# A change to a kernel

A Trainium2 kernel in raw Bass. Each change is traced through the code before it is run; then its result is given, and at the end why.

## The inputs

From the reference program:

~~~python
D_MODEL = 2048
BATCH = 1
SEQ = 512
DEPTH = 2
DEC_BATCH = 8
DEC_SEQ = 4
PAST_LEN = 1024
PAGE_SIZE = 128
N_A_LAYERS = DEPTH // 2
N_B_LAYERS = DEPTH - N_A_LAYERS
D_RNN = (D_MODEL * 5) // 4
LRU_BLOCK = 256
N_LRU_BLOCKS = D_RNN // LRU_BLOCK
CONV_W = 4
LRU_C = 8.0
HEAD_DIM = 128
N_HEADS = D_MODEL // HEAD_DIM
KV_HEADS = 4
GROUP = N_HEADS // KV_HEADS
ATT_WIDTH = N_HEADS * HEAD_DIM
KV_WIDTH = KV_HEADS * HEAD_DIM
Q_BLOCK = 128
LOGIT_BIAS_INIT = -8.0
EPS = 1e-6
kernel_name = "yoco_rglru_stickbreaking_step"
~~~

The reference program's inputs, by name, type and shape:

~~~text
x_prompt: float32 [1, 512, 2048]
x_sample: float32 [8, 4, 2048]
cache_k: float32 [80, 128, 4, 128]
cache_v: float32 [80, 128, 4, 128]
state_conv: float32 [8, 1, 3, 2560]
state_h: float32 [8, 1, 2560]
page_table: int32 [8, 8]
g_pre: float32 [2, 2048]
g_post: float32 [2, 2048]
a_w_in: float32 [1, 2048, 5120]
a_conv_w: float32 [1, 4, 2560]
a_conv_b: float32 [1, 2560]
a_w_r: float32 [1, 10, 256, 256]
a_b_r: float32 [1, 2560]
a_w_i: float32 [1, 10, 256, 256]
a_b_i: float32 [1, 2560]
a_lambda: float32 [1, 2560]
a_w_out: float32 [1, 2560, 2048]
kv_norm: float32 [2048]
w_k: float32 [2048, 512]
w_v: float32 [2048, 512]
b_w_in: float32 [1, 2048, 4096]
b_logit: float32 [1, 16]
b_w_out: float32 [1, 2048, 2048]
~~~

## The kernel

This version passes the check below. Parts that the changes do not touch are left out, as marked.

~~~python
from contextlib import ExitStack
import concourse.bass as bass
from concourse import mybir
F32 = mybir.dt.float32
F32R = mybir.dt.float32r
BF16 = mybir.dt.bfloat16
I32 = mybir.dt.int32
ALU = mybir.AluOpType
ACT = mybir.ActivationFunctionType
P = 128
D = 2048
KD = D // P
# ... lines 13 to 16 left out
HALF = TOK // 2
# ... lines 18 to 32 left out
UT = 8
# ... lines 34 to 37 left out
G_PRE0, G_PRE1, G_POST0, G_POST1, G_KV = range(5)
# ... lines 39 to 45 left out
B_FULL, B_SPLIT = KD - 6, 6
# ... lines 47 to 52 left out
E_FULL, E_SPLIT = KD - 6, 6
EH0 = E0 + 2 * E_FULL
H_UNITS = 4 * E_SPLIT
UNITS = EH0 + H_UNITS
# ... lines 57 to 59 left out
SQ3 = B_FULL + 2 * B_SPLIT
SE0 = SD0 + 2 * NKV + 2 * NH
SH0 = SE0 + E_FULL
RESIDUAL_AT = [2 * E_SPLIT + 2 + o * 9 // KD for o in range(KD)]
# ... lines 64 to 66 left out
LAST_PAIRS = E_FULL // 2 - 1
# ... lines 68 to 86 left out
    def done(self, ins):
        ins.then_inc(self.sem, 1)
        self.local += 1
        self.eng.wait_ge(self.sem, self.origin + self.local)
# ... lines 91 to 96 left out
def build(nc, a, out):
    ctx = ExitStack()
    with ctx:
        def sem(name):
            return ctx.enter_context(nc.semaphore(name))
        base = (nc.sbuf_base + 31) // 32 * 32 if isinstance(nc.sbuf_base, int) else 0
        at = [base]
        def sb(name, shape, dt=F32, offset=None):
            size = 2 if dt is BF16 else 4
            for n in shape[1:]:
                size *= n
            if offset is None:
                offset = at[0]
                at[0] += (size + 31) // 32 * 32
# ... lines 111 to 117 stand in the diff
        T, T_AT = sb("T", [P, 12, 572])
        RS, _ = sb("RS", [P, TOK])
        CH, CH_AT = sb("CH", [P, KR, CROWS])
        C8, _ = sb("C8", [P, 2, KR])
        SM, _ = sb("SM", [P, 8, KR])
        GN, _ = sb("GN", [P, KD, 5])
        SO, SO_AT = sb("SO", [P, KR, SCOLS])
        IDN, _ = sb("IDN", [P, P])
        ONE, _ = sb("ONE", [P, P])
        TRI, _ = sb("TRI", [P, 2, P], F32R)
        HIDE, _ = sb("HIDE", [P, 2 * P], BF16)
        IDR, _ = sb("IDR", [P, P], BF16)
        BIAS, _ = sb("BIAS", [P, NH])
        QS, QS_AT = sb("QS", [P, NH * NS + GRP * NT])
        KST, _ = sb("KST", [P, NKV, NS])
        VST, _ = sb("VST", [P, KVW])
        PT, _ = sb("PT", [1, NB * NPAGE], I32)
        KVP = [sb("KVP0", [P, 4, SEQ], F32R, offset=GWS_AT)[0], sb("KVP1", [P, 4, SEQ], F32R, offset=Y_AT + KD * TOK * 4)[0]]
        KPG = [sb("KPG0", [P, 4, KVW], offset=GWS_AT)[0], sb("KPG1", [P, 4, KVW], offset=U_AT + 2 * KD * TOK * 4)[0]]
        VPG, _ = sb("VPG", [P, 4, KVW], offset=U_AT + 2 * KD * TOK * 4 + 4 * KVW * 4)
        KPT, _ = sb("KPT", [P, 4, KVW], offset=Y_AT + KD * TOK * 4)
        WPT, _ = sb("WPT", [P, 2, SEQ], offset=GW_AT)
        RUN, _ = sb("RUN", [P, SEQ], offset=CH_AT)
        NEW, _ = sb("NEW", [P, KR * SCOLS], offset=SO_AT)
        YO, _ = sb("YO", [P, 3, D], offset=U_AT)
        YO0, _ = sb("YO0", [P, 2, D], offset=U_AT + 2 * KD * TOK * 4)
        RAW2, _ = sb("RAW2", [P, 2, UT, P], offset=GWS_AT)
        WS2, _ = sb("WS2", [P, 2, UT, P], F32R, offset=Y_AT + KD * TOK * 4)
        WS3, _ = sb("WS3", [P, 2, UT, P], F32R, offset=T_AT + 8 * 572 * 4)
        WSX, _ = sb("WSX", [P, 2, 2, UT, P], F32R, offset=U_AT + 32 * TOK * 4)
        NRM, _ = sb("NRM", [P, TOK], offset=U_AT + 32 * TOK * 4)
        XT, _ = sb("XT", [P, 3, 2, KQ, HALF], F32R, offset=Y_AT + 4 * TOK * 4)
        SUMS, _ = sb("SUMS", [P, 4, KQ, P], offset=Y_AT + 16 * TOK * 4)
        WSS, _ = sb("WSS", [P, 2, 2, KQ, P], F32R, offset=U_AT + 36 * TOK * 4)
        SNAP, _ = sb("SNAP", [P, 4, HALF], offset=QS_AT)
        XD0, _ = sb("XD0", [P, 2, KQ, HALF], offset=Y_AT + 16 * TOK * 4)
        XD1, _ = sb("XD1", [P, 2, KQ, HALF], offset=U_AT + 36 * TOK * 4)
# ... lines 155 to 160 stand in the diff
        DEPS, _ = sb("DEPS", [P, 1])
        SSQ, _ = sb("SSQ", [P, 4, 5])
        RT, _ = sb("RT", [P, 5, 5])
        xin, _ = sb("xin", [P, 5, D], offset=Y_AT)
        prow, _ = sb("prow", [CROWS, RNN], offset=GW_AT)
        grow, _ = sb("grow", [5, D], offset=U_AT + 20 * TOK * 4)
        srow, _ = sb("srow", [SCOLS, RNN], offset=GW_AT)
        PS = ctx.enter_context(nc.psum_tensor("PS", [P, 2, 2, 512], F32))
        Z = ctx.enter_context(nc.psum_tensor("Z", [P, 2, 2, 512], F32))
        xT = nc.dram_tensor("scratch_x", (KD, P, TOK), F32, kind="Internal").ap()
        x1T = nc.dram_tensor("scratch_x1", (KD, P, TOK), F32, kind="Internal").ap()
# ... lines 172 to 175 left out
        x_back = [sem(f"x_back{n}") for n in range(4)]
        x_back2 = [sem(f"x_back2{n}") for n in range(4)]
# ... lines 178 to 218 left out
        y_sum = sem("y_sum")
# ... lines 220 to 258 left out
        w_low = sem("w_low")
        unit_done = sem("unit_done")
        strip_out = sem("strip_out")
# ... lines 262 to 270 left out
        x_sq = sem("x_sq")
        sq_sum = sem("sq_sum")
# ... lines 273 to 328 left out
        def halves(ap):
            return ap.rearrange("p (a n) -> p a n", a=2)
        HALF_COLS = (0, P, HALF - P)
        def half(h):
            return slice(h * HALF, (h + 1) * HALF)
# ... lines 334 to 339 stand in the diff
        def b_tiles(v):
            return B_TILES[v % 3] if v < BH_UNITS else UT
        def pair(i, q):
            return 8 * i + 4 * q, 2 * (i - 1) + q
        def last_pair(e):
# ... lines 345 to 349 left out
        def c_bank(q, j, h):
            return (PS[:, 0] if j == 0 else (PS, Z)[q][:, 1])[:, h, 0:HALF]
        A_BANK = Z[:, 0, 0, 0:HALF]
        def gate_bank(n, i):
            return Z[:, n % 2] if i == 0 else (PS[:, 1], Z[:, 0], PS[:, 1], Z[:, 0] if i == NBLK - 1 else PS[:, 0])[n]
        def y_at(kt):
            return Y_GROUP[kt // 4] + kt % 4
        def half_raw(v):
            return (raw, RAW2)[v // 2 % 2][:, v % 2]
# ... lines 359 to 378 left out
        def _(sp):
# ... lines 380 to 387 left out
            def load_unit(m, slot, src, tiles=UT, reused=True):
                if reused:
                    sp.wait_ge(w_low, m - 1)
                sp.dma_start(raw[:, slot, 0:tiles, :], src).then_inc(unit_in[slot], 16)
# ... lines 392 to 432 left out
            sp.dma_start(BIAS[:], a["b_logit"].to_broadcast([P, NH])).then_inc(bias_in, 16)
# ... lines 434 to 449 left out
            def reload(h, o):
# ... lines 451 to 453 left out
                sp.dma_start(T[:, o % 4, half(h)], xT[o][:, half(h)]).then_inc((x_back, x_back2)[h][o % 4], 16)
# ... lines 455 to 466 left out
            def load_half_b(v):
                if v < 2:
                    sp.wait_ge(w_low, BH0 + v - 1)
                elif v < 4:
                    sp.wait_ge(state_out, 64)
                else:
                    sp.wait_ge(w_low, BH0 + v - 3)
# ... lines 474 to 490 left out
            for o in range(KD):
                sp.wait_ge(x1_sum[0], o + 1)
                sp.wait_ge(x1_sum[1], o + 1)
                sp.dma_start(x1T[o], Y[:, o, :]).then_inc(x1_kept, 16)
# ... lines 495 to 542 left out
            def load_last_pair(e):
                m, p, done = last_pair(e)
                for u in range(2):
                    for s in range(2):
                        if u:
                            sp.wait_ge(w_sum, s_base(p) + 4 - s)
                        col = (2 + 2 * e + s) * P
# ... lines 550 to 563 stand in the diff
                if v >= 4:
                    sp.wait_ge(w_low, EH0 + v - 3)
                elif v < 2:
                    sp.wait_ge(w_low, EH0 + v - 1)
                else:
                    sp.wait_ge(s_done, 3 * (PAIRS + LAST_PAIRS))
# ... lines 570 to 581 stand in the diff
                cols = slice(n * SEQ, (n + 1) * SEQ)
                sp.dma_start(y_p[0].rearrange("(t p) d -> p t d", p=P)[:, 2:4, cols], YO[:, 0:2, cols]).then_inc(stored, 16)
                sp.dma_start(y_s[:, cols], YO[0:NS, 2, cols]).then_inc(stored, 16)
            sp.wait_ge(stored, 128)
            sp.wait_ge(state_out, 64)
# ... lines 587 to 590 left out
        def _(pool):
# ... lines 592 to 611 left out
            def fold(of, m, slot, gain):
                pool.wait_ge(unit_in[slot], of * 8 + 16 * (m // 2 + 1 - RING2))
                g = GN[:, slot * UT:(slot + 1) * UT, gain:gain + 1].to_broadcast([P, UT, P])
                pool.tensor_tensor(raw[:, slot], raw[:, slot], g, ALU.mult).then_inc(w_fold, 1)
            def fold_first(n):
# ... lines 617 to 621 left out
                g = GN[:, n % 2 * UT:(n % 2 + 1) * UT, G_KV:G_KV + 1].to_broadcast([P, UT, P])
                pool.tensor_tensor(half_raw(v), half_raw(v), g, ALU.mult).then_inc(w_fold, 1)
            def add_square(n, par, norm_no, first):
                pool.wait_ge(x_sq, n + 1)
                sq = T[:, 4 + par, 0:TOK]
                if first:
                    if norm_no:
                        if norm_no == 1:
                            pool.wait_ge(ms_done, 1)
                        else:
                            pool.wait_ge(sq_sum, SQ3)
                    ins = pool.tensor_copy(T[:, 6, 0:TOK], sq)
                else:
                    pool.wait_ge(sq_sum, n)
                    ins = pool.tensor_tensor(T[:, 6, 0:TOK], T[:, 6, 0:TOK], sq, ALU.add)
# ... lines 637 to 654 left out
            def add_half_square(hs):
                cols = half(hs // B_SPLIT)
                pool.wait_ge(x_sq, B_FULL + hs + 1)
                pool.wait_ge(sq_sum, B_FULL + hs)
                pool.tensor_tensor(T[:, 6, cols], T[:, 6, cols], T[:, 4 + hs % 2, cols], ALU.add).then_inc(sq_sum, 1)
            for hs in range(2 * B_SPLIT - 2):
                if hs != B_SPLIT - 1:
                    add_half_square(hs)
# ... lines 663 to 692 left out
            for n in range(2):
                add_square(SQ3 + n, n, 3, n == 0)
            with pool.Fori(1, E_FULL // 2) as i:
                for n in range(2):
                    add_square(i * 2 + (SQ3 + n), n, 3, False)
# ... lines 698 to 701 left out
            for hs in range(2 * E_SPLIT):
                if hs % E_SPLIT == E_SPLIT - 1:
                    continue
                n = SQ3 + E_FULL + hs
                cols = half(hs // E_SPLIT)
                pool.wait_ge(x_sq, n + 1)
                pool.wait_ge(sq_sum, n)
                pool.tensor_tensor(T[:, 6, cols], T[:, 6, cols], T[:, 4 + hs % 2, cols], ALU.add).then_inc(sq_sum, 1)
# ... lines 710 to 712 left out
        def _(pe):
# ... lines 714 to 722 left out
            def unit(m, slot, s, tiles, hi_of, lo_of, first, last, wait_tile=None, at_tile=None):
                pe.wait_ge(w_low, m + 1)
# ... lines 725 to 731 left out
                ins.then_inc(unit_done, 1)
# ... lines 733 to 758 left out
            def first_tile(kt, strips=(0, 1)):
# ... lines 760 to 763 left out
                for s in strips:
                    if kt % UT == 0:
                        pe.wait_ge(w_low, 2 * (kt // UT) + s + 1)
                    ins = two_halves(PS[:, s], w[:, s, 0, kt % UT, :], w[:, s, 1, kt % UT, :], kt, KD + kt, kt == 0, kt == KD - 1)
                    if kt % UT == UT - 1:
                        ins.then_inc(unit_done, 1)
# ... lines 770 to 813 left out
            def two_strips(i, q):
                m, p = pair(i, q)
                pe.wait_ge(w_low, m + 1)
# ... lines 817 to 830 left out
                pe.wait_ge(w_low, m + 2)
# ... lines 832 to 835 left out
                pe.wait_ge(w_low, m + 3)
# ... lines 837 to 840 left out
                straight(0, q, 0, range(KQ, UT), False, False).then_inc(unit_done, 1)
                pe.wait_ge(s_low, DIFFS + 4 * p + 4)
                product(c_bank(q, 0, 1), s_of(0), x_of(KQ, 1), False, True, s_done)
                pe.wait_ge(w_low, m + 4)
                pe.wait_ge(p5_out, p + 1)
                straight(1, q, 1, range(UT), False, True).then_inc(unit_done, 1)
# ... lines 847 to 910 left out
            def half_unit_b(v):
                hs, o, h = b_strip(v)
                u = v % 3
                pe.wait_ge(w_low, BH0 + v + 1)
                if u == 0:
                    pe.wait_ge(strip_out, SBH0 + hs - 1)
# ... lines 917 to 921 left out
                ins.then_inc(unit_done, 1)
            def token_sums(z, h, last, squares):
                pe.matmul(z, ONE[:], T[:, 6, half(h)], start=True, stop=False, skip_group_check=True)
                pe.wait_ge(x_sq, squares)
# ... lines 926 to 950 left out
            pe.wait_ge(w_low, D0 + 1)
# ... lines 952 to 954 left out
            pe.wait_ge(w_low, D0 + 3)
            for kt in range(UT):
                first_head(0, kt, 1)
            for s in range(2):
                if s:
                    pe.wait_ge(w_low, D0 + 4)
# ... lines 961 to 965 left out
            for kt in range(KD):
                for s in range(2):
# ... lines 968 to 970 left out
                    if kt % UT == UT - 1:
                        ins.then_inc(unit_done, 1)
# ... lines 973 to 1178 left out
            def first_half(u, h, at_tile=None):
                pe.wait_ge(w_low, E0 + u + 1)
# ... lines 1181 to 1186 left out
                for c in range(UT):
# ... lines 1188 to 1191 left out
                    ins = three_pass(PS[:, 0, h, 0:HALF], WS[:, u, 0, c, :], WS[:, u, 1, c, :], U[:, x_hi(kt), cols],
                                     U[:, x_lo(kt), cols], kt == 0, kt == KD - 1)
                if h == 1:
                    ins.then_inc(unit_done, 1)
# ... lines 1196 to 1212 left out
            def last_strips(e):
                m, p, done = last_pair(e)
                q = e % 2
                pe.wait_ge(w_low, m + 1)
# ... lines 1217 to 1219 left out
                product(c_bank(q, 0, 0), w_of(0, KQ), x_of(KQ, 0), True, False, unit_done)
# ... lines 1221 to 1224 left out
                pe.wait_ge(w_low, m + 2)
                product(c_bank(q, 1, 0), w_of(1, KQ), xe_of(2), True, False, unit_done)
# ... lines 1227 to 1229 left out
                pe.wait_ge(w_low, m + 3)
# ... lines 1231 to 1234 left out
                straight(0, q, 0, range(KQ, UT), False, False).then_inc(unit_done, 1)
                pe.wait_ge(s_low, s_base(p) + 4)
                product(c_bank(q, 0, 1), e_of(0), x_of(KQ, 1), False, True, s_done)
                pe.wait_ge(w_low, m + 4)
                pe.wait_ge(p5_out, p + 1)
                straight(1, q, 1, range(UT), False, True).then_inc(unit_done, 1)
            for e in range(LAST_PAIRS):
                last_strips(e)
            def half_unit(v):
                hs, o, h = split_strip(v)
                u = v % 2
                pe.wait_ge(w_low, EH0 + v + 1)
                if u == 0:
                    pe.wait_ge(strip_out, SH0 + hs - 1)
                parts = half_parts(v)
                for c in range(UT):
                    kt = u * UT + c
                    ins = three_pass(PS[:, o % 2, h, 0:HALF], parts[:, 0, c, :], parts[:, 1, c, :],
                                     U[:, x_hi(kt), half(h)], U[:, x_lo(kt), half(h)], kt == 0, kt == KD - 1)
                ins.then_inc(unit_done, 1)
            def half_sums(h):
                if h == 1:
                    pe.wait_ge(y_sum, 1)
                pe.wait_ge(sq_sum, SQ3 + E_FULL + E_SPLIT * (h + 1) - 1)
# ... lines 1259 to 1265 stand in the diff
                    c = (2 * h + t) * P
                    ins = pe.transpose(Z[:, 1, o % 2, t * P:(t + 1) * P], Y[:, o, c:c + P], IDN[:])
                if h == 1:
                    ins = pe.transpose(Z[0:NS, 0, o % 2, 0:P], Y[:, o, SEQ:TOK], IDN[:])
                ins.then_inc(yt_done, 1)
            for v in range(H_UNITS):
                half_unit(v)
                if v == 2 * E_SPLIT:
# ... lines 1274 to 1278 left out
            for o in range(KD):
                if RESIDUAL_AT[o] + 2 >= H_UNITS:
# ... lines 1281 to 1284 left out
        def _(act):
            def high(m, slot, n, tiles=UT, done=None, folded=False):
                act.wait_ge(unit_done, m - 1 if done is None else done)
# ... lines 1288 to 1291 left out
                nc.scalar.activation(WS[:, slot, 0, 0:tiles, :], raw[:, slot, 0:tiles, :], ACT.Copy).then_inc(w_high, 1)
# ... lines 1293 to 1296 left out
            def root2():
                for h in range(2):
                    act.wait_ge(x1_squares[h], KD)
                seed(3, halves(RS[:]), Z[:, 0, :, 0:HALF])
# ... lines 1301 to 1304 left out
            def square_x(c, t):
# ... lines 1306 to 1309 left out
                nc.scalar.activation(T[0:rows, 4 + n % 2, 0:4 * P], xin[0:rows, t, c * 4 * P:(c + 1) * 4 * P], ACT.Square,
                                     accum_out=SSQ[0:rows, c, t:t + 1]).then_inc(ssq_done, 1)
            def x_split(f):
                act.wait_ge(x_out, f + 1)
                nc.scalar.activation(U[:, f, :], T[:, f % 4, 0:TOK], ACT.Copy,
                                     scale=GN[:, f, G_PRE0:G_PRE0 + 1]).then_inc(x_high, 1)
            def first_split(m):
                if m < 4:
                    act.wait_ge(unit_in[m % 2], 16 * (m // 2 + 1))
                    nc.scalar.activation((WS, WSX)[m // 2][:, m % 2, 0], raw[:, m % 2], ACT.Copy).then_inc(w_high, 1)
# ... lines 1320 to 1355 left out
            def chain_square(i):
                for j in range(2):
                    act.wait_ge(decay, i * 4 + 3 + j)
                    nc.scalar.activation(T[:, 10 + j, 0:TOK], T[:, 4 + j, 0:TOK], ACT.Square).then_inc(a_square, 1)
# ... lines 1360 to 1363 left out
            def sigmoid_gate(i, j):
                act.wait_ge(strip_out, i * 4 + (3 + j))
                nc.scalar.activation(T[:, j, SW:SW + TOK], Y[:, (2 * i + j) % 4, :], ACT.Sigmoid).then_inc(sg_ready, 1)
            def y_split(kt):
# ... lines 1368 to 1373 left out
                elif kt < 2 + KD:
                    act.wait_ge(unit_done, A_UNITS)
                else:
                    act.wait_ge(gates_done, 4 * NBLK)
                nc.scalar.activation(U[:, y_slot(kt, 0), :], Y[:, y_at(kt), :], ACT.Copy).then_inc(y_high, 1)
            def y_back(n):
                act.dma_start(Y[:, Y_GROUP[n]:Y_GROUP[n] + 4, :], yT[4 * n:4 * n + 4].rearrange("t p n -> p t n")).then_inc(into_y[n], 16)
            def y_store(i):
                act.wait_ge(y_done, 2 * i + 2)
                act.dma_start(yT[2 * i:2 * i + 2].rearrange("t p n -> p t n"), Y[:, 2 * i % 4:2 * i % 4 + 2, :]).then_inc(y_kept, 16)
# ... lines 1384 to 1386 left out
            def first_sum(m, p):
                act.wait_ge(unit_done, m)
                sum_high(p, 1, WS[:, 1, 0, 0:KQ, :])
            def second_half(m):
                act.wait_ge(unit_done, m)
                act.wait_ge(unit_in[1], loads(m))
                nc.scalar.activation(WS[:, 1, 0, KQ:UT, :], raw[:, 1, KQ:UT, :], ACT.Copy).then_inc(w_high, 1)
# ... lines 1394 to 1414 left out
            def x_scaled(kt):
                act.wait_ge(into_y[kt // 4], 48)
                nc.scalar.activation(XX[:, kt, :], XX[:, kt, :], ACT.Copy, scale=GN[:, kt, G_PRE0:G_PRE0 + 1]).then_inc(x_high, 1)
# ... lines 1418 to 1420 left out
            def keep(p, n):
                nc.scalar.activation(SNAP[:, n], A_BANK, ACT.Copy).then_inc(snap, 1)
# ... lines 1423 to 1438 left out
            def first_block():
# ... lines 1440 to 1450 left out
                act.wait_ge(unit_done, 7)
# ... lines 1452 to 1560 left out
            def square(n, par, src):
                if not isinstance(n, int) or n >= 2:
                    act.wait_ge(sq_sum, n - 1)
                nc.scalar.activation(T[:, 4 + par, 0:TOK], src, ACT.Square).then_inc(x_sq, 1)
            def pair_b(i, first):
                for n in range(6):
# ... lines 1567 to 1573 left out
                            y_split(kt)
                    if n == (5 if first else 4):
                        act.wait_ge(strip_out, i * 2 + (SB0 + 1))
                        square(i * 2, 0, y_one(Y[:, bass.ds(i * 2, 1), :]))
# ... lines 1578 to 1583 stand in the diff
                if v < 2:
                    act.wait_ge(unit_done, BH0 + v - 1)
                elif v >= 4:
                    act.wait_ge(unit_done, BH0 + v - 3)
                if v >= BH_UNITS:
# ... lines 1589 to 1594 left out
            def half_square_b(hs):
                o, h = b_strip(3 * hs)[1:]
                act.wait_ge(strip_out, SBH0 + hs + 1)
                act.wait_ge(sq_sum, B_FULL + hs - 1)
                nc.scalar.activation(T[:, 4 + hs % 2, half(h)], Y[:, o, half(h)], ACT.Square).then_inc(x_sq, 1)
            def first_root(h):
                act.wait_ge(sq_sum, B_FULL + B_SPLIT * (h + 1))
                seed(1 + h, RS[:, half(h)], Z[:, 1, 1, 0:HALF])
            def x1_split(h, o):
                act.wait_ge(x1_sum[h], o + 1)
                nc.scalar.activation(U[:, o, half(h)], Y[:, o, half(h)], ACT.Copy).then_inc(x1_high[h], 1)
# ... lines 1606 to 1609 left out
                nc.scalar.activation(T[:, 4 + o % 2, half(h)], Y[:, o, half(h)], ACT.Square).then_inc(x1_sq[h], 1)
# ... lines 1611 to 1625 left out
            for o in range(KD):
                x1_split(1, o)
                if o in (UT - 2, UT):
# ... lines 1629 to 1631 left out
                    nc.scalar.activation(T[:, 6 + which, half(0)], PS[:, which, 0, 0:HALF], ACT.Copy)
                if o == UT + 1:
                    high(D0 + 4, 0, 0, done=D0 + 1, folded=True)
            for which in range(2):
                act.wait_ge(unit_done, D0 + 3 + which)
                act.wait_ge(sq_sum, SQ3)
                nc.scalar.activation(T[:, 6 + which, half(1)], PS[:, which, 1, 0:HALF], ACT.Copy).then_inc(strip_out, 1)
# ... lines 1639 to 1687 left out
            def k_split(k):
                if k == 0:
                    act.wait_ge(kv_scaled, 1)
                    act.wait_ge(w_low, D0 + 4)
# ... lines 1692 to 1702 left out
            def gate_sigmoid(i, k, g):
# ... lines 1704 to 1707 left out
                src = T[:, 6, 0:TOK] if g else Y[:, k * GRP, :]
                nc.scalar.activation(T[:, 8, 0:TOK], src, ACT.Sigmoid).then_inc(sgb_ready, 1)
                if n < NH - 1:
                    act.preload_act_table_set("natural_log_exp_and_others")
# ... lines 1712 to 1757 left out
            def y2_split(o):
                act.wait_ge(unit_done, E0 - 1 if o < UT else E0)
                act.wait_ge(silu_done, GATES.index((o // GRP, o % GRP)) + 1)
                nc.scalar.activation(U[:, o, 0:SEQ], Y[:, o, 0:SEQ], ACT.Copy).then_inc(y2_high, 1)
            act.wait_ge(bias_in, 16)
            for n in range(4, D_UNITS):
# ... lines 1764 to 1784 left out
                if n == FIRST_STEP:
                    act.preload_act_table_set("natural_log_exp_and_others")
# ... lines 1787 to 1814 left out
                if n == D_UNITS - 1:
                    for o in range(4, UT):
                        y2_split(o)
                    act.preload_act_table_set("sigmoid_and_others")
                if kind == "gate" and j >= 1:
                    gate_sigmoid(n // 2 - 1, k, g)
            for j in range(D_UNITS - PAGES_AT - 2, NHALF):
                weight_copy(event(j))
            gate_sigmoid(D_UNITS // 2 - 1, NKV - 1, GRP - 1)
            high(E0 + 1, 1, (E0 + 1) // 2 - RING2)
            for o in range(UT, KD):
# ... lines 1826 to 1831 stand in the diff
                act.wait_ge(w_sum, s_base(PAIRS) - DIFFS + n + 1)
                nc.scalar.activation(to, (XD0, XDE)[n // 2][:, n % 2], ACT.Copy).then_inc(s_high, 1)
            high(E0 + 2, 0, (E0 + 2) // 2 - RING2)
            act.wait_ge(y2_new, 1)
# ... lines 1836 to 1841 left out
            def square_of(o):
                act.wait_ge(strip_out, SE0 + o + 1)
                square(SQ3 + o, o % 2, Y[:, o, :])
# ... lines 1845 to 1862 left out
                act.wait_ge(strip_out, done)
                keep(p, 2)
                high(m + 4, 0, (m + 4) // 2 - RING2)
            for e in range(LAST_PAIRS):
                last_strips(e)
# ... lines 1868 to 1876 stand in the diff
            def stage(h, o):
                act.wait_ge(yt_done, KD * h + o + 1)
                cols = slice(o * P, (o + 1) * P)
                if h == 1:
                    nc.scalar.activation(YO[0:NS, 2, cols], Z[0:NS, 0, o % 2, 0:P], ACT.Copy)
                nc.scalar.activation((YO0, YO)[h][:, 0:2, cols], Z[:, 1, o % 2, 0:2 * P].rearrange("p (t n) -> p t n", t=2),
                                     ACT.Copy).then_inc(yt_out, 1)
            def half_high(v):
                if v >= 4:
                    act.wait_ge(unit_done, EH0 + v - 3)
                elif v < 2:
                    act.wait_ge(unit_done, EH0 + v - 1)
# ... lines 1889 to 1892 left out
                else:
                    act.wait_ge(unit_in[v % 2], 16 * (EH0 // 2 - RING2 + v // 4 + 1))
                nc.scalar.activation(half_parts(v)[:, 0], half_raw(v), ACT.Copy).then_inc(w_high, 1)
            half_high(1)
            square_of(E_FULL - 1)
            for v in range(H_UNITS):
                if v + 2 < H_UNITS:
# ... lines 1900 to 1902 left out
                if v == 2 * E_SPLIT + 1:
# ... lines 1904 to 1907 left out
            half_square(2 * E_SPLIT - 1)
            half_root(1)
            for o in range(KD):
                if RESIDUAL_AT[o] + 3 >= H_UNITS:
# ... lines 1912 to 1915 left out
        def _(dve):
            steps = Steps(dve, dve_step)
            V = nc.vector
            def low(m, slot, tiles=UT):
                dve.wait_ge(w_high, m + 1)
                V.tensor_tensor(WS[:, slot, 1, 0:tiles, :], raw[:, slot, 0:tiles, :],
                                WS[:, slot, 0, 0:tiles, :].bitcast(F32), ALU.subtract).then_inc(w_low, 1)
            V.memset(SSQ[:], 0.0).then_inc(ssq_clear, 1)
            dve.wait_ge(rows_t, 1)
            rows = PS[:, 1, 0, 0:5 * KD].rearrange("p (t c) -> p t c", c=5)
            V.tensor_copy(GN[:, :, 0:1], rows[:, :, 0:1])
            V.tensor_scalar(GN[:, :, 1:5], rows[:, :, 1:5], ROOT_D, None, ALU.mult).then_inc(rows_c, 1)
            def refine(n, r, t, total):
                dve.wait_ge(ms_root, n)
                ins = V.scalar_tensor_tensor(t, total, D * EPS, r, ALU.add, ALU.mult)
# ... lines 1931 to 1936 left out
                steps.done(V.scalar_tensor_tensor(r, t, 1.5, r, ALU.add, ALU.mult))
            def first_rest(m):
                dve.wait_ge(w_high, m + 1)
                ws = (WS, WSX)[m // 2 % 2] if m < 4 else WS
                V.tensor_tensor(ws[:, m % 2, 1], raw[:, m % 2], ws[:, m % 2, 0].bitcast(F32), ALU.subtract).then_inc(w_low, 1)
# ... lines 1942 to 1952 left out
            def x_rest(f):
                dve.wait_ge(x_high, f + 1)
                V.scalar_tensor_tensor(U[:, KD + f, :], T[:, f % 4, 0:TOK], GN[:, f, G_PRE0:G_PRE0 + 1],
                                       U[:, f, :].bitcast(F32), ALU.mult, ALU.subtract).then_inc(x_low, 1)
            ms, y, r, t = (RT[:, n, :] for n in range(4))
            for f in range(KD):
# ... lines 1959 to 1966 left out
                if f == KD - 2:
                    dve.wait_ge(ssq_done, 20)
                    steps.done(V.tensor_tensor(SSQ[:, 0:2, :], SSQ[:, 0:2, :], SSQ[:, 2:4, :], ALU.add))
                    steps.done(V.tensor_tensor(ms, SSQ[:, 0, :], SSQ[:, 1, :], ALU.add))
                    V.tensor_scalar(ms, ms, 1.0 / D, EPS, ALU.mult, ALU.add).then_inc(ms_out, 1)
# ... lines 1972 to 1975 left out
            steps.done(V.tensor_scalar(t, t, -0.5, 1.5, ALU.mult, ALU.add))
# ... lines 1977 to 1982 left out
            steps.done(V.tensor_copy(RS[:], z_flat(0)))
# ... lines 1984 to 1986 left out
            def norm2():
                low(D0 + 5, 1)
                refine(4, halves(RS[:]), halves(NRM[:]), Z[:, 0, :, 0:HALF])
            def y_tile(i, j):
                return Y[:, (2 * i + j) % 4, :]
# ... lines 1992 to 1995 left out
            def branch_half(i, j, h, c):
                xp = T[:, j, :]
                if h == 0:
                    V.tensor_tensor(xp[:, SW:SW + HALF], c, RS[:, 0:HALF], ALU.mult)
                    return
                V.tensor_tensor(xp[:, SW + HALF:XPS], c[:, 0:SEQ - HALF], RS[:, HALF:SEQ], ALU.mult)
                V.tensor_tensor(sequences(xp)[:, :, SW:SW + NT], c[:, SEQ - HALF:HALF].rearrange("p (b t) -> p b t", t=NT),
                                RS[:, SEQ:TOK].rearrange("p (b t) -> p b t", t=NT), ALU.mult).then_inc(strip_out, 1)
# ... lines 2004 to 2009 left out
            def first_strip_low(i, q):
                m, p = pair(i, q)
                dve.wait_ge(unit_done, m + 3)
# ... lines 2013 to 2022 left out
            def second_strip(i, q):
                m, p = pair(i, q)
                dve.wait_ge(unit_done, m + 4)
# ... lines 2026 to 2033 left out
            def p5_sum(p, q):
                dve.wait_ge(snap, 3 * p + 2)
                dve.wait_ge(p_done, 2 * p + 2)
                V.tensor_tensor(SNAP[:, 1], SNAP[:, 1], c_bank(q, 1, 1), ALU.add).then_inc(p5_out, 1)
# ... lines 2038 to 2041 left out
            def weight_sums(m, p):
# ... lines 2043 to 2046 left out
                V.tensor_tensor(SUMS[:, 0], a21, a22, ALU.add).then_inc(w_sum, 1)
# ... lines 2048 to 2052 left out
            def second_weights(m, p):
                sum_low(p, 1, WS[:, 1, :, 0:KQ, :])
                dve.wait_ge(w_high, m + 2)
                V.tensor_tensor(WS[:, 1, 1, KQ:UT, :], raw[:, 1, KQ:UT, :], WS[:, 1, 0, KQ:UT, :].bitcast(F32),
                                ALU.subtract).then_inc(w_low, 1)
# ... lines 2058 to 2071 left out
            def first_strip(j):
                dve.wait_ge(unit_done, 3 + j)
                branch_half(0, j, 0, PS[:, j, 0, 0:HALF])
                branch_half(0, j, 1, PS[:, j, 1, 0:HALF])
            def out_gate(i, j):
                dve.wait_ge(unit_done, 4 + 2 * (j + 1))
                V.tensor_tensor(halves(y_tile(i, j)), PS[:, j % 2, :, 0:HALF], halves(RS[:]), ALU.mult).then_inc(strip_out, 1)
# ... lines 2079 to 2085 left out
            def one_minus_a2(i):
                for j in range(2):
                    dve.wait_ge(a_square, i * 2 + (j + 1))
                    q = T[:, 10 + j, 0:TOK]
                    V.scalar_tensor_tensor(q, q, 1.0, T[:, 8 + j, 0:TOK], ALU.add, ALU.mult).then_inc(q_ready, 1)
# ... lines 2091 to 2227 left out
            def out_tile(of, m, n, par):
                dve.wait_ge(unit_done, m)
                V.tensor_copy(halves(y_one(Y[:, bass.ds(of + n, 1), :])), PS[:, par, :, 0:HALF]).then_inc(strip_out, 1)
# ... lines 2231 to 2252 left out
            def half_low_b(v):
                dve.wait_ge(w_high, BH0 + v + 1)
                parts = half_parts(v)[:, :, 0:b_tiles(v)]
                V.tensor_tensor(parts[:, 1], half_raw(v)[:, 0:b_tiles(v)], parts[:, 0].bitcast(F32), ALU.subtract).then_inc(w_low, 1)
            def half_out_b(hs):
                o, h = b_strip(3 * hs)[1:]
                dve.wait_ge(unit_done, BH0 + 3 * hs + 3)
                V.tensor_copy(Y[:, o, half(h)], PS[:, o % 2, h, 0:HALF]).then_inc(strip_out, 1)
            def first_norm(h):
                refine(2 + h, RS[:, half(h)], T[:, 7, half(h)], Z[:, 1, 1, 0:HALF])
            def x1_tile(h, o):
                y = Y[:, o, half(h)]
                steps.done(V.scalar_tensor_tensor(y, y, GN[:, o, G_POST0:G_POST0 + 1], RS[:, half(h)], ALU.mult, ALU.mult))
                dve.wait_ge((x_back, x_back2)[h][o % 4], 16 * (o // 4 + 1))
                V.tensor_tensor(y, y, T[:, o % 4, half(h)], ALU.add).then_inc(x1_sum[h], 1)
            def x1_rest(h, o):
                dve.wait_ge(x1_high[h], o + 1)
                V.tensor_tensor(U[:, KD + o, half(h)], Y[:, o, half(h)], U[:, o, half(h)].bitcast(F32), ALU.subtract).then_inc(x1_low[h], 1)
# ... lines 2271 to 2297 left out
            for which in range(2):
                dve.wait_ge(strip_out, SD0 + 1 + which)
                V.tensor_tensor(T[:, 6 + which, 0:TOK], T[:, 6 + which, 0:TOK], RS[:], ALU.mult).then_inc(kv_scaled, 1)
# ... lines 2301 to 2303 left out
            def softplus(k, g, s):
# ... lines 2305 to 2308 left out
                V.scalar_tensor_tensor(T[:, 2, q], T[:, 0, q], 0.0, T[:, 1, q], ALU.max, ALU.add).then_inc(sp_ready, 1)
# ... lines 2310 to 2332 left out
            def strip(i):
                kind, k, g = STRIPS[i]
                ps = PS[:, i % 2]
                dve.wait_ge(unit_done, D0 + 2 * i + 2)
                if kind == "q":
# ... lines 2338 to 2340 left out
                    V.tensor_tensor(qs, ps[:, 1, SEQ - HALF:HALF].rearrange("p (b t) -> p b t", t=NT),
                                    RS[:, SEQ:TOK].rearrange("p (b t) -> p b t", t=NT), ALU.mult).then_inc(strip_out, 1)
# ... lines 2343 to 2352 left out
                V.tensor_tensor(halves(to), ps[:, :, 0:HALF], halves(RS[:]), ALU.mult).then_inc(strip_out, 1)
# ... lines 2354 to 2401 left out
            def new_logits():
# ... lines 2403 to 2406 left out
                V.tensor_scalar(new_z, SC[:, 0:NS], SCALE, LBIAS, ALU.mult, ALU.add).then_inc(d_zout, 1)
# ... lines 2408 to 2425 left out
            def logits(j):
# ... lines 2427 to 2429 left out
                V.tensor_scalar(DZ[j % 2], SC, SCALE, LBIAS, ALU.mult, ALU.add).then_inc(d_zout, 1)
            def run_sums(j):
# ... lines 2432 to 2439 left out
                V.tensor_tensor_scan(DI[j % 2][:, ::-1], RUN[:, ::-1], DL[j % 2][:, ::-1], 0.0, ALU.mult, ALU.add).then_inc(d_scan, 1)
                dve.wait_ge(d_scan, j + 1)
                V.tensor_tensor(DZ[j % 2], DZ[j % 2], DI[j % 2], ALU.subtract).then_inc(d_arg, 1)
            def y2_rest(o):
                dve.wait_ge(y2_high, o + 1)
                V.tensor_tensor(U[:, KD + o, 0:SEQ], Y[:, o, 0:SEQ], U[:, o, 0:SEQ].bitcast(F32), ALU.subtract).then_inc(y2_low, 1)
# ... lines 2446 to 2500 left out
            for h in range(2):
                dve.wait_ge(silu_done, NH)
                dve.wait_ge(d_turned, h + 1)
                for k in range(NKV):
                    n0 = SEQ + 4 * h * NT
                    y = Y[:, k * GRP:(k + 1) * GRP, n0:n0 + 4 * NT].rearrange("p g (b t) -> p g b t", t=NT)
# ... lines 2507 to 2511 left out
            V.tensor_tensor(U[:, KD:2 * KD, SEQ:TOK], Y[:, 0:KD, SEQ:TOK], U[:, 0:KD, SEQ:TOK].bitcast(F32),
# ... lines 2513 to 2519 left out
            def first_half_out(e):
                m, p, done = last_pair(e)
                dve.wait_ge(unit_done, m + 3)
                dve.wait_ge(snap, 3 * p + 1)
                V.tensor_tensor(Y[:, 2 + 2 * e, half(0)], SNAP[:, 0], c_bank(e % 2, 0, 0), ALU.add)
            def second_half_out(e):
                m, p, done = last_pair(e)
                dve.wait_ge(s_done, 3 * p + 3)
                V.tensor_tensor(Y[:, 2 + 2 * e, half(1)], SNAP[:, 1], c_bank(e % 2, 0, 1), ALU.add).then_inc(strip_out, 1)
            def other_strip_out(e):
                m, p, done = last_pair(e)
                dve.wait_ge(unit_done, m + 4)
                dve.wait_ge(snap, 3 * p + 3)
                V.tensor_tensor(Y[:, 3 + 2 * e, half(0)], SNAP[:, 2], c_bank(e % 2, 1, 0), ALU.add)
                V.tensor_tensor(Y[:, 3 + 2 * e, half(1)], SNAP[:, 2], c_bank(e % 2, 1, 1), ALU.add).then_inc(strip_out, 1)
# ... lines 2535 to 2553 left out
            last_difference(0, XD0[:, 0], Y[:, 0:KQ, half(1)], Y[:, 0:KQ, half(0)])
            last_difference(1, XD0[:, 1], Y[:, KQ:UT, half(1)], XD0[:, 0])
            last_difference(2, XDE[:, 0], Y[:, KQ:UT, half(0)], XD0[:, 1])
# ... lines 2557 to 2559 left out
            last_difference(3, XDE[:, 1], Y[:, KQ:UT, half(1)], Y[:, 0:KQ, half(1)])
            last_difference_low(2, XTE[2])
            out_tile(0, E0 + 2, 0, 0)
            low(E0 + 4, 0)
            last_difference_low(3, XTE[1])
            weight_sums(E0 + 4, PAIRS)
            for e in range(LAST_PAIRS):
                last_strips(e)
# ... lines 2568 to 2582 stand in the diff
                V.tensor_tensor(parts[:, 1], half_raw(v), parts[:, 0].bitcast(F32), ALU.subtract).then_inc(w_low, 1)
            half_low(1)
            for v in range(H_UNITS):
                if v + 2 < H_UNITS:
                    half_low(v + 2)
                if v and v % 2 == 0:
                    half_out(v // 2 - 1)
                if v == 2 * E_SPLIT + 1:
# ... lines 2591 to 2601 stand in the diff
_OUTS = [(1, SEQ, D), (NB, NT, D), (1, 1, SW, RNN), (1, 1, RNN), (1, SEQ, NKV, DH), (1, SEQ, NKV, DH),
         (NB, 1, SW, RNN), (NB, 1, RNN), (NB, NT, NKV, DH), (NB, NT, NKV, DH)]
def kernel(**inputs):
    import numpy as _np
    import concourse.bacc as _bacc
# ... lines 2607 to 2619 left out
~~~

## The check

Each version is built for the chip and then run in the instruction-level simulator with its race detector on. The run must end, and the outputs must be finite and agree with the reference within bounds. A version can fail by a data race, a semaphore race, a deadlock, NaN or inf, wrong values, a read of memory that it has not written, or a refusal by the build. The simulator fills memory that was never written with NaN and refuses most reads of bytes that still belong to an earlier tile. The race detector takes semaphore waits and drains, with what follows from them, as order. Queue order serves between TensorE's matmuls and transposes, except in the row-tile case below; on another engine it does not order a compute instruction's write after an earlier compute instruction's read, whatever the distance. It also counts as data races, when nothing orders them, two engines on one PSUM bank and 32-partition quadrant, reads included; two matmuls from different row tiles of one tiling mode into one bank and quadrant; and two Pool instructions in which different Q7 cores both read or both write the same 16 partitions, the cores being counted from each operand's start partition. A wait on an engine's compute instruction covers its earlier compute instructions. Most reads of SBUF or PSUM bytes last written under another tensor's name are refused, padding included.

## Change 1, to the kernel above

~~~diff
--- before.py
+++ after.py
@@ -111,7 +111,7 @@
             return nc.alloc_sbuf_tensor_at(name, list(shape), dt, offset=offset), offset
         U, U_AT = sb("U", [P, 40, TOK], F32R)
         Y, Y_AT = sb("Y", [P, KR, TOK])
-        raw, _ = sb("raw", [P, 2, UT, P])
+        raw, RAW_AT = sb("raw", [P, 2, UT, P])
         WS, _ = sb("WS", [P, 2, 2, UT, P], F32R)
         GW, GW_AT = sb("GW", [P, 2, 2, BLK])
         GWS, GWS_AT = sb("GWS", [P, 2, 2, 2, BLK], F32R)
@@ -155,6 +155,7 @@
         WSE, _ = sb("WSE", [P, 2, 2, KQ, P], F32R, offset=GWS_AT)
         XTE = [sb(f"XTE{n}", [P, 2, KQ, HALF], F32R, offset=at_)[0] for n, at_ in
                enumerate((U_AT + 32 * TOK * 4, Y_AT + 10 * TOK * 4, U_AT + 36 * TOK * 4, T_AT))]
+        XR, _ = sb("XR", [P, 4, HALF], offset=RAW_AT)
         XDE, _ = sb("XDE", [P, 2, KQ, HALF], offset=T_AT + 8 * 572 * 4)
         WARM, _ = sb("WARM", [P, 1])
         XX, _ = sb("XX", [P, UT, TOK], offset=Y_AT + 8 * TOK * 4)
@@ -334,6 +335,8 @@
         def split_strip(v):
             hs = v // 2
             return hs, E_FULL + hs % E_SPLIT, hs // E_SPLIT
+        def residual_place(g):
+            return (T[:, 0:4, half(1)], T[:, 0:4, half(0)], SNAP[:], XR[:])[g]
         def b_strip(v):
             hs = v // 3
             return hs, B_FULL + hs % B_SPLIT, hs // B_SPLIT
@@ -550,14 +553,16 @@
                         load_unit(m + 2 * u + s, s, w_out_b[:, u * UT:(u + 1) * UT, col:col + P])
             for e in range(LAST_PAIRS):
                 load_last_pair(e)
-            def reload_half(h, o):
-                n = KD * h + o
+            def reload_half(o):
                 sp.wait_ge(x1_kept, 16 * KD)
-                if n >= 4:
-                    sp.wait_ge(y_sum, n - 3)
+                if o >= 4:
+                    sp.wait_ge(y_sum, o - 3)
                 else:
                     sp.wait_ge(d_out, 1)
-                sp.dma_start(T[:, o % 4, half(h)], x1T[o][:, half(h)]).then_inc(x_back[o % 4], 16)
+                sp.dma_start(T[:, o % 4, half(0)], x1T[o][:, half(0)]).then_inc(x_back[o % 4], 16)
+            def reload_second(g):
+                sp.dma_start(residual_place(g), x1T[4 * g:4 * g + 4][:, :, half(1)].rearrange("t p n -> p t n"))\
+                    .then_inc(x_back2[g], 16)
             for v in range(H_UNITS):
                 hs, o, h = split_strip(v)
                 u = v % 2
@@ -570,12 +575,17 @@
                 sp.dma_start(half_raw(v), w_out_b[:, u * UT:(u + 1) * UT, o * P:(o + 1) * P])                    .then_inc((unit_in, half_in)[v // 2 % 2][u], 16)
                 if v == 2 * E_SPLIT:
                     for r in range(4):
-                        reload_half(0, r)
+                        reload_half(r)
+                    reload_second(0)
+                    sp.wait_ge(strip_out, SH0)
+                    reload_second(2)
                 for r in range(4, KD):
                     if min(RESIDUAL_AT[r - 4] + 4, H_UNITS - 1) == v:
-                        reload_half(0, r)
-            for o in range(KD):
-                reload_half(1, o)
+                        reload_half(r)
+            sp.wait_ge(w_low, EH0 + H_UNITS - 2)
+            reload_second(3)
+            sp.wait_ge(y_sum, KD)
+            reload_second(1)
             y_p, y_s = out[0], out[1].rearrange("b t d -> (b t) d")
             for n in range(4):
                 sp.wait_ge(yt_out, KD + 4 * n + 4)
@@ -1259,7 +1269,7 @@
                 token_sums(Z[:, 0, 1, 0:HALF], h, (2 * E_SPLIT - 1) % 2, SQ3 + E_FULL + E_SPLIT * (h + 1))
             def turn_out(h, o):
                 n = KD * h + o
-                pe.wait_ge(y_sum, n + 1)
+                pe.wait_ge(y_sum, KD + o // 2 + 1 if h else o + 1)
                 if n >= 2:
                     pe.wait_ge(yt_out, n - 1)
                 for t in range(2):
@@ -1578,6 +1588,7 @@
                 act.wait_ge(strip_out, i * 2 + (SB0 + 2))
                 square(i * 2 + 1, 1, y_one(Y[:, bass.ds(i * 2 + 1, 1), :]))
             pair_b(0, True)
+            act.preload_act_table_set("natural_log_exp_and_others")
             with act.Fori(1, B_FULL // 2) as i:
                 pair_b(i, False)
             def half_high_b(v):
@@ -1826,6 +1837,7 @@
                 y2_split(o)
                 if o == 10:
                     sums_copy(1)
+            act.preload_act_table_set("natural_log_exp_and_others")
             act.wait_ge(d_out, 1)
             nc.scalar.activation(U[:, 0:KD, SEQ:TOK], Y[:, 0:KD, SEQ:TOK], ACT.Copy).then_inc(y2_new_high, 1)
             def last_difference_high(n, to):
@@ -1868,9 +1880,13 @@
             square_of(E_FULL - 2)
             def half_square(hs):
                 o, h = split_strip(2 * hs)[1:]
-                act.wait_ge(strip_out, SH0 + hs + 1)
+                if h:
+                    act.wait_ge(unit_done, EH0 + 2 * hs + 2)
+                else:
+                    act.wait_ge(strip_out, SH0 + hs + 1)
                 act.wait_ge(sq_sum, SQ3 + E_FULL + hs - 1)
-                nc.scalar.activation(T[:, 4 + hs % 2, half(h)], Y[:, o, half(h)], ACT.Square).then_inc(x_sq, 1)
+                of = PS[:, o % 2, h, 0:HALF] if h else Y[:, o, half(h)]
+                nc.scalar.activation(T[:, 4 + hs % 2, half(h)], of, ACT.Square).then_inc(x_sq, 1)
             def half_root(h):
                 act.wait_ge(sq_sum, SQ3 + E_FULL + E_SPLIT * (h + 1))
                 seed(4 + h, RS[:, half(h)], Z[:, 0, 1, 0:HALF])
@@ -2568,15 +2584,30 @@
             other_strip_out(LAST_PAIRS - 1)
             def half_out(hs):
                 o, h = split_strip(2 * hs)[1:]
-                dve.wait_ge(unit_done, EH0 + 2 * hs + 2)
-                V.tensor_copy(Y[:, o, half(h)], PS[:, o % 2, h, 0:HALF]).then_inc(strip_out, 1)
+                if h:
+                    dve.wait_ge(x_sq, SQ3 + E_FULL + hs + 1)
+                    V.tensor_scalar(Y[:, o, half(1)], PS[:, o % 2, 1, 0:HALF], GN[:, o, G_POST1:G_POST1 + 1], None,
+                                    ALU.mult).then_inc(strip_out, 1)
+                else:
+                    dve.wait_ge(unit_done, EH0 + 2 * hs + 2)
+                    V.tensor_copy(Y[:, o, half(0)], PS[:, o % 2, 0, 0:HALF]).then_inc(strip_out, 1)
+            def weighted(o):
+                dve.wait_ge(x_sq, SQ3 + o + 1)
+                V.tensor_scalar(Y[:, o, half(1)], Y[:, o, half(1)], GN[:, o, G_POST1:G_POST1 + 1], None, ALU.mult)
             def half_norm(h):
                 refine(5 + h, RS[:, half(h)], T[:, 7, half(h)], Z[:, 0, 1, 0:HALF])
-            def half_residual(h, o):
-                y = Y[:, o, half(h)]
-                steps.done(V.scalar_tensor_tensor(y, y, GN[:, o, G_POST1:G_POST1 + 1], RS[:, half(h)], ALU.mult, ALU.mult))
-                dve.wait_ge(x_back[o % 4], 16 * (5 + 4 * h + o // 4))
-                V.tensor_tensor(y, y, T[:, o % 4, half(h)], ALU.add).then_inc(y_sum, 1)
+            def half_residual(o):
+                y = Y[:, o, half(0)]
+                steps.done(V.scalar_tensor_tensor(y, y, GN[:, o, G_POST1:G_POST1 + 1], RS[:, half(0)], ALU.mult, ALU.mult))
+                dve.wait_ge(x_back[o % 4], 16 * (5 + o // 4))
+                V.tensor_tensor(y, y, T[:, o % 4, half(0)], ALU.add).then_inc(y_sum, 1)
+            def second_residual(o):
+                g, c = divmod(o, 4)
+                y = Y[:, o:o + 2, half(1)]
+                steps.done(V.tensor_tensor(y, y, RS[:, half(1)].rearrange("p (o n) -> p o n", o=1).to_broadcast([P, 2, HALF]), ALU.mult))
+                if c == 0:
+                    dve.wait_ge(x_back2[g], 16 * 5)
+                V.tensor_tensor(y, y, residual_place(g)[:, c:c + 2], ALU.add).then_inc(y_sum, 1)
             def half_low(v):
                 dve.wait_ge(w_high, EH0 + v + 1)
                 parts = half_parts(v)
@@ -2591,11 +2622,13 @@
                     half_norm(0)
                 for o in range(KD):
                     if RESIDUAL_AT[o] == v:
-                        half_residual(0, o)
+                        half_residual(o)
+                if 1 <= v <= E_FULL:
+                    weighted(v - 1)
             half_out(2 * E_SPLIT - 1)
             half_norm(1)
-            for o in range(KD):
-                half_residual(1, o)
+            for o in range(0, KD, 2):
+                second_residual(o)
 _INS = ["x_prompt", "x_sample", "cache_k", "cache_v", "state_conv", "state_h", "page_table", "g_pre", "g_post",
         "a_w_in", "a_conv_w", "a_conv_b", "a_w_r", "a_b_r", "a_w_i", "a_b_i", "a_lambda", "a_w_out", "kv_norm",
         "w_k", "w_v", "b_w_in", "b_logit", "b_w_out"]
~~~

### Trace

1. Hunks in order.
- `raw` now returns `RAW_AT`; new `XR` [P,4,HALF] aliases `raw`.
- `residual_place(g)`: T[0:4] half 1, T[0:4] half 0, SNAP, XR.
- SP: `reload_half` serves half 0 only; `reload_second(g)` loads four x1T strips on `x_back2[g]`. Groups 0 and 2 are issued at v=12, then group 3 after `w_low`, then group 1 after `y_sum`.
- PE: `turn_out` wait for h=1 becomes `KD + o // 2 + 1`.
- ACT: two table preloads added; `half_square` for h=1 reads PS after `unit_done`.
- DVE: `half_out` for h=1 waits on `x_sq` and scales by GN; new `weighted`, `second_residual`; `half_residual` serves half 0.

2. Numbers. KD=16, E_FULL=10, E_SPLIT=6, H_UNITS=24, UT=8. SEQ 512 plus 8×4 sample tokens gives TOK=544, HALF=272, consistent with `c[:, SEQ - HALF:HALF]`. SQ3=22. RESIDUAL_AT = 14,14,15,15,16,16,17,17,18,19,19,20,20,21,21,22.

3. XR size. 4×272×4 = 4352 bytes; `raw` is 2×8×128×4 = 8192 bytes, slot 0 being bytes 0..4095. XR fits and covers slot 0 plus 256 bytes of slot 1. No space is added.

4. Is `raw` still in use when group 3 lands? `half_raw(v)` is `(raw, RAW2)[v // 2 % 2][:, v % 2]`: v=20,21 use raw, v=22,23 use RAW2. Last readers of raw: ACT `half_high(21)` and DVE `half_low(21)`. `half_unit(v)` waits `w_low >= EH0+v+1`, so `half_low(21)` raises w_low to EH0+22 = `EH0 + H_UNITS - 2`, the new wait. `half_low(21)` waits `w_high >= EH0+22`, which covers ACT. The loads into raw for v=20,21 finished before ACT read them. XR is written by the DMA under its own name before `second_residual` reads it, and raw is not read afterwards in the printed lines. Closed by that wait.

5. Group 0 into T[0:4] half 1 at v=12. It follows `reload_half(0..3)`, which wait `x1_kept >= 256` and `d_out >= 1` on the SP sequencer. Columns 272..543 are disjoint from the half-0 loads. Does XTE[3], at T_AT, still get read? It spans 2×KQ×272×4 bytes; with KQ=4 (inferred from `range(KQ, UT)`) that is 8704 bytes, over T rows 0..3 in both halves. Its PE readers are the last pairs, before `half_unit(0)`. At v=12 SP has waited `w_low >= EH0+9`, i.e. `half_low(8)`, which waits `half_high(8)`, which waits `unit_done >= EH0+5`. That covers all earlier PE work and DVE's last-pair work. Ordered.

6. Group 2 into SNAP. Last readers: `other_strip_out(3)` reads SNAP[:,2] and raises `strip_out`. LAST_PAIRS=4; strips o=2..9 come from pairs, and `square_of(o)` waits SE0+o+1, so strip 9 gives SE0+10 = SH0. `sp.wait_ge(strip_out, SH0)` covers that instruction and earlier DVE ones. ACT's `keep` writes are covered through `snap >= 3p+3`. SNAP aliases QS, but the DMA writes under the name SNAP. No conflict.

7. Group 1 into T[0:4] half 0. The last readers are `half_residual(12..15)`; `y_sum >= 16` is the add of o=15. The earlier loads into those bytes were waited through `x_back`. Closed by `sp.wait_ge(y_sum, KD)`.

8. `x_back2` count. In phase B, `x1_tile(1,o)` waits `16*(o//4+1)`: four loads per semaphore, 64. One new DMA makes 80 = `16 * 5`. The Trainium skill, "DMA: Bandwidth & Descriptors", warns that two DMAs in flight on one semaphore can satisfy a wait early; here each group has its own semaphore and the four old loads were long consumed. `x_back` for half 0 stays 80..128. For c=2 the wait at c=0 already held the DVE queue.

9. `y_sum`. 16 increments from half 0, then 8 from `second_residual(0,2,..,14)`, ending at 24. `turn_out(1,o)`: o=0,1 wait 17; o=7 waits 20 (pair 6,7 is the fourth); o=15 waits 24. `half_sums(1)` waits 1. All are reachable and match the writers.

10. PSUM for h=1. PS[:, o%2, 1] is bank 2(o%2)+1. hs=6: o=10, units v=12,13 end at `unit_done` EH0+14 = EH0+2·6+2. ACT squares from PS and raises x_sq to 22+10+6+1 = 39; DVE `half_out(6)` waits exactly 39, so the two readers of the bank are serial, as the Trainium skill, "PSUM — Partial Sum Buffer", requires even for reads. PE reuses the bank at hs=8 after `strip_out >= SH0+7`, which is `half_out(6)` and through it ACT. hs=11: x_sq 44, from `half_square(11)` after the loop. Meanwhile PE writes the other parity's bank. An ACT read of PSUM and a DVE `tensor_scalar` with one PSUM input and an SBUF pointer scalar are legal.

11. Deadlock from the reversed dependency? The ACT call site for `half_square` in the loop is left out (lines 1900 to 1902). `half_square(hs)` needs units to 2hs+1, which need `half_low(2hs+1)`, issued by DVE at v=2hs−1, and `half_out(hs−2)`. DVE reaches `half_out(hs)` at v=2hs+2 just after `half_low(2hs+4)`, which needs `half_high(2hs+4)`. In the passing code `half_square(hs)` waited on `half_out(hs)`, so it sat after `half_high(2hs+4)` on ACT. The next ACT items, `half_high(2hs+5)` and later, come from DVE needs issued after `half_out(hs)` only if the square precedes `half_high(2hs+5)` or that call needs nothing from `half_out(hs)`. `half_high(2hs+5)` waits `unit_done >= EH0+2hs+2` and a load gated by `half_low(2hs+1)`: nothing from `half_out(hs)`. `half_high(2hs+6)` needs unit 2hs+2, gated by `half_out(hs−1)`; also free. `half_high(2hs+8)` would need `half_out(hs)`, but PE-side `half_sums(0)` after v=12 and the `sq_sum` chain point to an earlier square. The `sq_sum >= n−1` wait comes from Pool, which waits only on earlier squares. No cycle in the printed lines.

12. `weighted(o)`, o=0..9 at v=1..10. It rewrites Y[:,o,half 1] after `x_sq >= 23+o`, the full-width square of strip o; o=9 needs 32, `square_of(9)`, issued before ACT's loop. The DVE writer of the strip raised `strip_out`, which ACT waited on, so the read-after-write is ordered. PE reads U, not Y. The difference operands read from Y rows 0..7 were DVE reads before later increments waited through x_sq. `weighted` has no increment, but `refine` ends in `steps.done` before `second_residual` reads; the same covers `half_out(11)`.

13. Values. Old: (y·g)·RS + x1. New: strips 0..9 get g from `weighted`, 10..15 from `half_out`, each once and after the unscaled square; then ·RS broadcast over the middle dimension, then + residual. Group g slot c holds strip 4g+c via `t p n -> p t n`; `[:, c:c+2]` matches o, o+1. `steps.done` orders multiply and add.

14. Preloads. Lines 1711 and 1786 show the call is accepted on ACT; both new ones sit outside `Fori` bodies and touch no buffer. The Trainium skill, "ScalarE: Activation LUTs", states the compiler places a load before any activation needing another set.

15. Weighing. No fault was traced. The riskiest new access is the group-3 DMA over `raw`, closed by `sp.wait_ge(w_low, EH0 + H_UNITS - 2)`; next is the PSUM read pair, closed by `dve.wait_ge(x_sq, SQ3 + E_FULL + hs + 1)`. The version is expected to pass.

Verdict before the run: it passes the check (chance of passing: 80 in 100).

### Result

The version passed the check. It also gave the right result on a Trainium2 chip.

## Why change 1 passed

A near version failed with a data race:

~~~text
PsumBankConflict: PSUM bank conflict (core 0): Activation READ(PS) and the earlier DVE READ(PS) both use PSUM bank 1, partitions 0-31, and nothing orders them: the earlier instruction is DVE instruction #1904 and engine Activation is only synchronized with DVE instructions through #1898.
[cut]
~~~

From that version to this one:

~~~diff
--- before.py
+++ after.py
@@ -1257,6 +1257,4 @@
                 if u == 0:
                     pe.wait_ge(strip_out, SH0 + hs - 1)
-                    if hs >= E_SPLIT + 2:
-                        pe.wait_ge(x_sq, SQ3 + E_FULL + hs - 1)
                 parts = half_parts(v)
                 for c in range(UT):
@@ -2587,9 +2585,10 @@
             def half_out(hs):
                 o, h = split_strip(2 * hs)[1:]
-                dve.wait_ge(unit_done, EH0 + 2 * hs + 2)
                 if h:
+                    dve.wait_ge(x_sq, SQ3 + E_FULL + hs + 1)
                     V.tensor_scalar(Y[:, o, half(1)], PS[:, o % 2, 1, 0:HALF], GN[:, o, G_POST1:G_POST1 + 1], None,
                                     ALU.mult).then_inc(strip_out, 1)
                 else:
+                    dve.wait_ge(unit_done, EH0 + 2 * hs + 2)
                     V.tensor_copy(Y[:, o, half(0)], PS[:, o % 2, 0, 0:HALF]).then_inc(strip_out, 1)
             def weighted(o):
~~~

The weakest place is the new second reader of the output bank. For h=1, ACT's `half_square` now reads `PS[:, o % 2, h, 0:HALF]` after `unit_done`, and DVE's `half_out` reads the same bank. The check counts two engines on one bank and quadrant as a race, reads included. The Trainium skill, "PSUM — Partial Sum Buffer", states that such a pair raises a collision error on trn2 and can return wrong data.

`dve.wait_ge(x_sq, SQ3 + E_FULL + hs + 1)` keeps it right: for hs=6 it waits 22+10+6+1 = 39, the increment of `half_square(6)`, so DVE reads after ACT. The passing kernel had no ACT read there: `half_square` read `Y` after `strip_out`.

In the near version both engines waited on `unit_done >= EH0 + 2 * hs + 2`, ACT on `sq_sum` as well, and nothing ordered the two reads. The message reports an Activation read and an earlier DVE read of PS in bank 1; likely `half_square(6)` and `half_out(6)`, the first of the strips o=10, 12 and 14 that use `PS[:, 0, 1]`. Its `pe.wait_ge(x_sq, ...)` held back only TensorE's rewrite. That wait is unneeded here: `strip_out >= SH0 + hs - 1` is `half_out(hs - 2)`, which now follows the square.

The trace in hindsight. Step 10 decided it: it found both readers, counted 39 and named the wait.

Step 11's unit and load counts stand: for v=2hs+6 the wait `EH0 + v - 3` is EH0+2hs+3, met by unit 2hs+2, and for v=2hs+5 the load waits `w_low >= EH0+2hs+2`, raised by `half_low(2hs+1)`. Its sentence that the `sq_sum` wait of `half_square` comes from Pool is false for one count: Pool's loop skips hs=5 and 11 by `continue`, so the 38 that `half_square(7)` waits for is not Pool's, and likely TensorE raises it in `half_sums(0)`, whose end is left out. The printed waits of `half_sums(0)` need no square after `half_square(5)`, so no cycle follows. Step 12's "PE reads U, not Y" holds only for the matmuls of the units: `turn_out` transposes `Y`, after its `y_sum` wait.

Step 11 rested on the left-out call site of `half_square`; step 5 inferred KQ=4; step 2 inferred TOK=544; step 8 took four earlier loads per `x_back2` semaphore from the waits. The pass settles the deadlock doubt and the `16 * 5` count.

To carry over. When a change moves an ACT read from the SBUF copy to the PSUM bank that DVE also evacuates, check that one reader waits on the other's completion; a shared wait on the matmul orders neither. Then recheck that TensorE's reuse wait covers both readers.
